# A change to a kernel

A Trainium2 kernel in raw Bass for eight cores. Each change is traced through the code before it is run; then its result is given, and at the end why.

## The inputs

From the reference program:

~~~python
D_MODEL = 1024
BATCH = 1
SEQ = 512
DEPTH = 1
MEM_LEN = 256
HEAD_DIM = 64
N_FOX_HEADS = (D_MODEL // 2) // HEAD_DIM
N_MOBA_HEADS = (D_MODEL // 2) // HEAD_DIM
FOX_WIDTH = N_FOX_HEADS * HEAD_DIM
MOBA_WIDTH = N_MOBA_HEADS * HEAD_DIM
MIX_WIDTH = FOX_WIDTH + MOBA_WIDTH
IN_COLS = 3 * FOX_WIDTH + N_FOX_HEADS + 3 * MOBA_WIDTH
FOX_Q_BLOCK = 128
MOBA_BLOCK = 256
MOBA_TOP_K = 3
MOBA_Q_BLOCK = 32
N_CROSS_HEADS = 4
CROSS_HEAD_DIM = D_MODEL // N_CROSS_HEADS
D_FF = 128 * (-(-(8 * D_MODEL // 3) // 128))
CONV_WIDTH = 3
EPS = 1e-6
kernel_name = "hymba_fox_moba_convffn_layer"
_drawn_inputs = setup_inputs
def setup_inputs(seed: int = 0) -> dict:
    key = jax.random.key(seed)
    ks = jax.random.split(key, 24)
    f32 = jnp.float32
    nrm = lambda k, shape, s: jax.random.normal(k, shape, f32) * s
    gain = lambda k, shape: 1.0 + 0.02 * jax.random.normal(k, shape, f32)
    L = DEPTH
    return {
        "x": jax.random.normal(ks[0], (BATCH, SEQ, D_MODEL), f32),
        "mem": jax.random.normal(ks[1], (BATCH, MEM_LEN, D_MODEL), f32),
        "g_mix": gain(ks[2], (L, D_MODEL)),
        "w_in": nrm(ks[3], (L, D_MODEL, IN_COLS), D_MODEL ** -0.5),
        "b_forget": 3.0 + 0.5 * jax.random.normal(ks[4], (L, N_FOX_HEADS), f32),
        "g_fox": gain(ks[5], (L, FOX_WIDTH)),
        "g_moba": gain(ks[6], (L, MOBA_WIDTH)),
        "w_out": nrm(ks[7], (L, MIX_WIDTH, D_MODEL), MIX_WIDTH ** -0.5),
        "g_cross": gain(ks[8], (L, D_MODEL)),
        "g_mem": gain(ks[9], (L, D_MODEL)),
        "w_q_mem": nrm(ks[10], (L, D_MODEL, D_MODEL), D_MODEL ** -0.5),
        "w_kv_mem": nrm(ks[11], (L, D_MODEL, 2 * D_MODEL), D_MODEL ** -0.5),
        "w_o_mem": nrm(ks[12], (L, D_MODEL, D_MODEL), D_MODEL ** -0.5),
        "g_ffn": gain(ks[13], (L, D_MODEL)),
        "w_up": nrm(ks[14], (L, D_MODEL, 2 * D_FF), D_MODEL ** -0.5),
        "conv_w": nrm(ks[15], (L, CONV_WIDTH, D_FF), CONV_WIDTH ** -0.5),
        "conv_b": nrm(ks[16], (L, D_FF), 0.02),
        "w_down": nrm(ks[17], (L, D_FF, D_MODEL), D_FF ** -0.5),
        "g_final": gain(ks[18], (D_MODEL,)),
    }
def setup_inputs(seed=0):
    import zlib
    import numpy as np
    out = dict(_drawn_inputs(seed))
    spreads = {}
    factors = {'g_fox': 5.136,
     'g_moba': 5.024,
     'g_cross': 8.0,
     'g_mem': 8.0,
     'g_ffn': 4.792,
     'conv_b': 7.341,
     'g_final': 2.907}
    for name, (base, spread) in spreads.items():
        noise = np.random.default_rng([zlib.crc32(name.encode()), seed]).standard_normal(out[name].shape)
        drawn = base * np.exp(spread * noise) if base else spread * noise
        out[name] = __import__('jax').numpy.asarray(drawn.astype(out[name].dtype))
    for name, factor in factors.items():
        out[name] = (out[name] * factor).astype(out[name].dtype)
    return out
~~~

## The kernel

This version passes the check below. Parts that the changes do not touch are left out, as marked.

~~~python
from contextlib import ExitStack, contextmanager
import numpy as np
import concourse.bass as bass
from concourse import mybir
F32 = mybir.dt.float32
F32R = mybir.dt.float32r
I32 = mybir.dt.int32
ALU = mybir.AluOpType
ACT = mybir.ActivationFunctionType
AX_X = mybir.AxisListType.X
P = 128
NCORES = 8
EPS = 1e-6
BIG = 1.0e30
FLT_MAX = 3.0e38
SEQ, D, MEM = 512, 1024, 256
HD = 64
NH = 8
GW = NH * HD
FF = 2816
TAPS = 3
NX, XD = 4, 256
OWN = SEQ // NCORES
CARRY = TAPS - 1
TOK = OWN + CARRY
KT, NT, MT, FT = D // P, SEQ // P, MEM // P, FF // P
NPAIR = GW // P
CH = 1024
NBLK = 6
LAST_F = FF - 512 * (NBLK - 1)
W_IN = 12
MEMK0 = 2 * W_IN
MEMV0 = MEMK0 + KT
WO0 = MEMV0 + 2
MEMV1 = WO0 + 8
WQ0 = MEMV1 + 2
MEMV2 = WQ0 + 8
XO0 = MEMV2 + 4
UP0 = XO0 + 8
DN0 = UP0 + 8 * (NBLK - 1) + 4
NW = DN0 + FT
KQ_ORDER = [[("K", 0), ("K", 1), ("K", 2)] + [("Q", j) for j in range(KT // 2)] + [("K", 3)],
            [("K", p) for p in range(NPAIR)] + [("Q", j) for j in range(KT // 2)]]
def kq_chunk(kind, g, i):
    return W_IN * g + KQ_ORDER[g].index((kind, i))
XO_ORDER = [(j, half) for j in range(NX - 2) for half in range(2)] + \
           [(j, half) for half in range(2) for j in (NX - 2, NX - 1)]
DN_J = FT // 2
DN_ORDER = [(j, half) for j in range(DN_J - 2) for half in range(2)] + \
           [(j, half) for half in range(2) for j in (DN_J - 2, DN_J - 1)]
DN_END = [(DN_J - 1, half) for half in range(2)]
def memv_chunk(c):
    return (MEMV0, MEMV1, MEMV2, MEMV2 + 2)[c]
CUT_CHUNKS = sorted({kq_chunk("K", g, p) for g in range(2) for p in range(NPAIR)} |
                    {W_IN * g + 8 + i for g in range(2) for i in range(4)} | set(range(MEMK0, MEMV0)) |
                    {memv_chunk(c) + i for c in range(4) for i in range(2)} |
                    {UP0 + 8 * b + kk for b in range(NBLK) for kk in range(4)})
DIRECT = set(range(NW)) - set(CUT_CHUNKS)
USE_ORDER = list(range(MEMV0)) + list(range(WO0, WO0 + 8)) + [MEMV0, MEMV0 + 1] + list(range(WQ0, WQ0 + 8)) + \
            [MEMV1, MEMV1 + 1] + list(range(MEMV2, MEMV2 + 2)) + list(range(XO0, XO0 + 4)) + \
            [MEMV2 + 2, MEMV2 + 3] + list(range(XO0 + 4, NW))
USED = [USE_ORDER.index(c) + 1 for c in range(NW)]
def ring_order():
    k3 = kq_chunk("K", 0, 3)
    order = [("xT", 0), ("w", 0)] + [("xT", i) for i in range(1, 4)] + \
            [("w", 1), ("xs", 0), ("xs", 1), ("w", 2), ("xs", 2), ("xs", 3), ("w", 3), ("w", 4), ("w", k3)]
    for c in [c for c in range(5, NW) if c != k3]:
        order += {W_IN + 2: [("ms", 0)], W_IN + 3: [("ms", 1)], W_IN + 4: [("mT", 0)], W_IN + 5: [("mT", 1)]}.get(c, [])
        order.append(("w", c))
    return order
RING = ring_order()
NRING = len(RING)
RPOS = {e: r for r, e in enumerate(RING)}
CUT = [e[0] in ("xT", "mT") or e[0] == "w" and e[1] not in DIRECT for e in RING]
HALVED = (("xT", 0), ("w", 0), ("xT", 1))
def pieces(e):
    return 2 if e[0] == "xT" or e == ("w", 0) else 1
SPLITS = [sum(cut * pieces(e) for e, cut in zip(RING[:r + 1], CUT)) for r in range(NRING)]
SPLITS[0] = SPLITS[1] = SPLITS[2]
ROUNDS = SPLITS
X_PIECE = [1, 3, 4, 5] + [SPLITS[RPOS[("xT", k // 2)]] - 1 + k % 2 for k in range(4, KT)]
W0_PIECE = [2, 6]
SQUARED = [sum(e[0] in ("xs", "ms") for e in RING[:r + 1]) for r in range(NRING)]
RAW = 8
HL = 4
OPENING = {("w", MEMV0 + 1): ("X", 2), ("w", WO0 + 1): ("T", 2), ("w", WO0 + 3): ("K", 4), ("w", WQ0 + 2): ("H", 8),
           ("w", MEMV2 + 2): ("V", 2), ("w", XO0 + 4): ("S", 1), ("w", UP0 + 4): ("G", 2), ("w", UP0 + 8): ("F", 2),
           ("w", UP0 + 16): ("M", 4)}
SLOT_KIND = ["R"] * RAW + [kind for kind, n in OPENING.values() for _ in range(n)]
SLOTS = len(SLOT_KIND)
FIRST_OF = {kind: e for e, (kind, _) in OPENING.items()}
def free_after(e):
    if e[0] != "w":
        return -1
    return USED[e[1]] + 0.5 if e[1] in DIRECT else USED[e[1]] - 3
def ring_slots():
    slots, uses, before = [], [], []
    free, last = {s: s - 2 * RAW for s in range(RAW)}, {}
    n = RAW
    for r, e in enumerate(RING):
        for s in range(n, n + OPENING.get(e, ("", 0))[1]):
            free[s], n = -1, s + 1
        s = min(free, key=lambda s: (free[s], s)) if r >= RPOS[("w", W_IN)] else r % RAW
        before.append(last.get(s))
        last[s] = r
        slots.append(s)
        uses.append(slots.count(s))
        free[s] = free_after(e)
        if SLOT_KIND[s] == "T":
            del free[s]
    return slots, uses, before
SLOT, USE, BEFORE = ring_slots()
def cut_slots():
    slots, last = {}, {}
    for i, c in enumerate(CUT_CHUNKS):
        slots[c] = i % HL
        last[c] = CUT_CHUNKS[i - HL] if i >= HL else None
    return slots, last
CUT_SLOT, CUT_BEFORE = cut_slots()
UNITS = []
for _g in range(2):
    UNITS += [("K", _g, p) for p in range(NPAIR)] + [("V", _g, 0, 0)]
    UNITS += [("V", _g, 0, i) for i in range(1, NT)] + [("V", _g, 1, i) for i in range(NT)]
UNITS += [("MK", m) for m in range(KT)]
UNITS += [("MV", c, i) for c in range(4) for i in range(MT)]
UPOS = {u: n for n, u in enumerate(UNITS)}
HI_UNITS = [sum(u[0] in ("K", "MK") for u in UNITS[:n + 1]) for n in range(len(UNITS))]
K_UNITS = [sum(u[0] in ("K", "MK") for u in UNITS[:n + 1]) for n in range(len(UNITS))]
def next_cut(c):
    return next((n for n in CUT_BEFORE if CUT_BEFORE[n] == c), None)
def last_chunk(u):
    if u[0] == "K":
        return kq_chunk(*u)
    if u[0] == "V" and u[3] == NT - 1:
        return W_IN * u[1] + 8 + 2 * u[2] + 1
    if u[0] == "MK":
        return MEMK0 + u[1]
    if u[0] == "MV" and u[2] == MT - 1:
        return memv_chunk(u[1]) + 1
    return None
PLAIN = [sum(last_chunk(u) is None for u in UNITS[:n + 1]) for n in range(len(UNITS))]
def first_steps():
    pe, ew, late = [], [], []
    seen = RPOS[("w", 2)]
    def cut_chunk(c):
        nonlocal seen
        for r in range(seen + 1, RPOS[("w", c)] + 1):
            if RING[r][0] != "w":
                ew.append(RING[r])
            elif RING[r][1] not in DIRECT:
                ew.append(("W", RING[r][1]))
        seen = max(seen, RPOS[("w", c)])
    def cut_after(c):
        n = next_cut(c)
        if n is not None and n < MEMV1:
            cut_chunk(n)
    def unit(u, chunks=()):
        pe.append(u)
        ew.append(u)
        for c in chunks:
            cut_after(c)
        if u[0] in ("K", "MK"):
            ew.append((u[0] + "L",) + u[1:])
        ew.extend(late)
        late.clear()
    def attend(*steps):
        for s in steps:
            pe.append(s)
            ew.append(s)
            if s[0] == "S":
                ew.append(("N", s[1]))
            if s[0] == "Y":
                late.append(("YS", s[1]))
    def group(g, tail):
        c0 = W_IN * g
        S, T, Y = (lambda t: ("S", 5 * g + t)), (lambda t: ("T", 5 * g + t)), (lambda p: ("Y", NPAIR * g + p))
        if g == 0:
            pe.extend([("K", 0, 1), ("K", 0, 2), ("RX",)] + [("Q", 0, j) for j in range(KT // 2)])
            ew.extend([("RX",), ("K", 0, 0), ("K", 0, 1), ("KL", 0, 0), ("KL", 0, 1)])
            cut_chunk(kq_chunk("K", 0, 3))
            ew.append(("K", 0, 2))
            cut_chunk(W_IN - 4)
            ew.append(("KL", 0, 2))
            cut_chunk(W_IN - 3)
            ew.extend([("C0",), ("QS", 0), ("C1",)])
            unit(("K", 0, 3))
        else:
            for p in range(NPAIR):
                if p >= 2:
                    cut_after(c0 + p)
                unit(("K", g, p))
                if p < len(tail):
                    attend(*tail[p])
                cut_after(c0 + p)
                if p == 2:
                    ew.append(("MN",))
            ew.append(("MS",))
            pe.extend([("Q", g, j) for j in range(KT // 2)])
            cut_after(c0 + 4)
            ew.append(("QS", g))
        ew.append(("QT", g))
        if g:
            cut_after(c0 + 5)
        unit(("V", g, 0, 0))
        if g == 0:
            ew.extend([("C2",), ("C3",)])
        steps = [[S(0)], [S(1)], [T(0), S(2)], [T(1)], [Y(0), S(3)], [T(2)], [T(3), S(4)], [Y(1), T(4)], [Y(2)], [Y(3)]]
        if g == 0:
            steps.insert(0, [])
        for n in range(2 * NT - 1):
            c, i = divmod(n + 1, NT)
            unit(("V", g, c, i), (c0 + 8 + 2 * c, c0 + 9 + 2 * c) if i == NT - 1 else ())
            if (g, n) == (1, 1):
                pe.append(("RM",))
                ew.append(("RM",))
            attend(*steps.pop(0))
            if (g, n) == (0, 0):
                cut_chunk(W_IN - 2)
                cut_chunk(W_IN - 1)
        return steps
    tail = group(1, group(0, []))
    tail = [[tail[0][0]], [tail[0][1]], tail[1], [], tail[2]]
    for m in range(KT):
        unit(("MK", m))
        if m < len(tail):
            attend(*tail[m])
        cut_after(MEMK0 + m)
        if m == KT - 1:
            pe.append(("YN",))
            ew.append(("YN",))
    return pe, ew
def hymba_layer(nc, stream, own, own_t, small, const, g_final, out):
    with ExitStack() as ctx:
        def sb(name, shape, dt=F32):
            return ctx.enter_context(nc.sbuf_tensor(name, shape, dt))
        def sem(name):
            return ctx.enter_context(nc.semaphore(name))
        bank = [ctx.enter_context(nc.psum_tensor(f"bank{b}", [P, 512], F32)) for b in range(8)]
        PJ, SC, PT, YB = bank[0:3], bank[3:5], bank[5:7], bank[7]
        @contextmanager
        def in_turn():
            with ExitStack() as turn_ctx:
                yield lambda name, shape, dt=F32: turn_ctx.enter_context(nc.sbuf_tensor(name, shape, dt))
        raw = sb("raw", [P, 6, CH])
        w_h, w_l = sb("w_h", [P, HL, CH], F32R), sb("w_l", [P, HL, CH], F32R)
        vec = sb("vec", [P, 193])
        cst = sb("cst", [P, 665 + OWN])
        ident = cst[:, 0:P]
        pos, pos_c, keep, ones = cst[:, 128:129], cst[:, 129:130], cst[:, 130:131], cst[:, 136:137]
        h = sb("h", [P, D])
        h_t = sb("h_t", [P, KT, TOK])
        xot = sb("xot", [P, KT, TOK])
        qx_h, qx_l = sb("qx_h", [P, KT, TOK], F32R), sb("qx_l", [P, KT, TOK], F32R)
        y_f = sb("y_f", [P, KT, TOK])
        sq = sb("sq", [P, KT, TOK])
        ones_row = y_f[0:NH, :, :].rearrange("p k t -> p (k t)")[:, 0:SEQ]
        y_sq, y_acc = sq[:, 0, :], sq[:, 1:3, :]
        ones_all = sb("ones_all", [P, P])
        r_q = sb("r_q", [P, TOK])
        nmax = sb("nmax", [P, 4])
        CLOW, CPACK = 32, 48
        ZLOW = 32
        def carried(t, d, hh):
            return t[d, :, 2 * hh:2 * hh + 2]
        def carried_low(t, d, hh):
            return t[d, :, CLOW + 2 * hh:CLOW + 2 * hh + 2]
        def carried_of(t, p):
            return t[:, :, :].rearrange("p a b -> p (a b)")[:, CPACK * p:CPACK * (p + 1)]
        k_s = sb("k_s", [P, 2, SEQ])
        r_spread = k_s[:, 0, :]
        lg = sb("lg", [P, 2, SEQ])
        with ExitStack() as early:
            wf = early.enter_context(nc.sbuf_tensor("wf", [P, KT, ZLOW + NH], F32R))
        pr = sb("pr", [P, 2, SEQ])
        prx = lg[:, :, :].rearrange("p a b -> p (a b)")
        fz = [lg[0:NH, 0, :], lg[0:NH, 1, :], pr[0:NH, 0, :], pr[0:NH, 1, :]]
        minima, sums, inv_s = sb("minima", [P, 16]), sb("sums", [P, 16]), sb("inv_s", [P, 16])
        S_X, S_MEM, S_H1, S_H2, S_FIN = range(5)
        ss, ms, mh, rm = (sb(n, [P, 5, 8]) for n in ("ss", "ms", "mh", "rm"))
        NEWTON = 3
        rs = sb("rs", [P, 5, NEWTON + 1, 8])
        halves = sb("halves", [P, 3])
        r_x, r_g, r_dup = sb("r_x", [P, 1]), sb("r_g", [P, 1]), sb("r_dup", [P, 1])
        with in_turn() as sbt:
            q_f = sbt("q_f", [P, NPAIR, TOK])
            q_h, q_l = sbt("q_h", [P, NPAIR, P], F32R), sbt("q_l", [P, NPAIR, P], F32R)
            qc = sbt("qc", [P, NPAIR, CPACK + 4], F32R)
            c_hl = sbt("c_hl", [P, SEQ], F32R)
            s_low = sbt("s_low", [16, SEQ])
            f_mask, dist = sbt("f_mask", [P, SEQ]), sbt("dist", [P, SEQ])
            fc_mask, mc_bias = sbt("fc_mask", [16, SEQ]), sbt("mc_bias", [16, SEQ])
            m_bias = sbt("m_bias", [P, 2, SEQ])
            pt = sbt("pt", [P, 2, NT, 2 * TOK])
            pc = sbt("pc", [P, NT, 16])
        more_h = sb("more_h", [P, 8, CH])
        with in_turn() as sbt:
            sel = sbt("sel", [P, 528 + CPACK - 16], F32R)
            r_row = sbt("r_row", [P, SEQ + MEM])
        with in_turn() as sbt:
            xp_f = sbt("xp_f", [P, 2 * NX, TOK])
        with in_turn() as sbt:
            gf = sbt("gf", [P, D])[0:OWN, :]
        sb("past_r_row", [P, 1328])
# ... lines 304 to 331 left out
        V_MIX, V_MEM, V_Y, V_CROSS, V_FFN, V_CW, V_CB, V_B, V_WF = 0, 8, 16, 24, 32, 40, 106, 128, 129
        def col(k):
            return vec[:, k:k + 1]
# ... lines 335 to 373 left out
        PE_STEPS, EW_STEPS = first_steps()
        FINAL = (slice(0, 512), slice(512, 768), slice(768, D))
        def flat(t):
            return t[:, :, :].rearrange("p a b -> p (a b)")
        def cut_slot(c):
            return w_h[:, CUT_SLOT[c], :], w_l[:, CUT_SLOT[c], :]
        def w_view(c, kind):
            n = {"F": P, "V": 256, "T": 512}[kind]
            return tuple(w.rearrange("p (k n) -> p k n", n=n) for w in cut_slot(c))
        def unit_done(eng, s):
            c = last_chunk(s)
            if c is None:
                eng.wait_ge(pj_done, PLAIN[UPOS[s]])
            else:
                eng.wait_ge(used, USED[c])
        def chunk_ready(eng, c):
            if c in DIRECT:
                entry_landed(eng, RPOS[("w", c)])
            else:
                eng.wait_ge(split, SPLITS[RPOS[("w", c)]])
        def entry(r):
            s = SLOT[r]
            views = [raw[:, n, :] for n in range(6)] + [more[:, n, :] for n in (6, 7)] + \
                    [more_x[:, n, :] for n in range(2)] + [more_t[:, n, :] for n in range(2)] + \
                    [more[:, n, :] for n in range(4)] + [more_h[:, n, :] for n in range(8)] + \
                    [more[:, n, :] for n in (4, 5)] + [flat(k_s)] + [more_f[:, n, :] for n in (0, 2, 1, 3)] + \
                    [more_m[:, n, :] for n in range(4)]
            return views[s]
        def entry_landed(eng, r):
            eng.wait_ge(landed[SLOT[r]], 16 * USE[r])
        def round_w(act, c):
            r = RPOS[("w", c)]
            entry_landed(act, r)
            if CUT_BEFORE[c] is not None:
                act.wait_ge(used, USED[CUT_BEFORE[c]])
            nc.scalar.activation(cut_slot(c)[0], entry(r), ACT.Copy).then_inc(rounded, 1)
        def cut_w(dve, c):
            r = RPOS[("w", c)]
            dve.wait_ge(rounded, ROUNDS[r])
            o_h, o_l = cut_slot(c)
            nc.vector.tensor_tensor(o_l, entry(r), o_h.bitcast(F32), ALU.subtract).then_inc(split, 1)
        def inv_rms(dve, s, sums_in, rows, n, width, base=None):
            done = 0
            cols = [slice(e, e + 1) for e in range(n)] if n <= 2 else [slice(0, n)]
            def done_step(per_column):
                nonlocal done
                done += per_column * len(cols)
                dve.wait_ge(rms[s], done)
            for e in cols:
                x = sums_in[:, e]
                if base is None:
                    nc.vector.tensor_scalar(ms[0:rows, s, e], x, 1.0 / width, EPS, ALU.mult, ALU.add)\
                      .then_inc(rms[s], 1)
                    nc.vector.tensor_scalar(mh[0:rows, s, e], x, -0.5 / width, -0.5 * EPS, ALU.mult, ALU.add)\
                      .then_inc(rms[s], 1)
                else:
                    nc.vector.scalar_tensor_tensor(out=ms[0:rows, s, e], in0=x, scalar=1.0 / width, in1=base[0],
                                                   op0=ALU.mult, op1=ALU.add).then_inc(rms[s], 1)
                    nc.vector.scalar_tensor_tensor(out=mh[0:rows, s, e], in0=x, scalar=-0.5 / width, in1=base[1],
                                                   op0=ALU.mult, op1=ALU.add).then_inc(rms[s], 1)
            done_step(2)
            for e in cols:
                nc.vector.tensor_scalar(rs[0:rows, s, 0, e].bitcast(I32), ms[0:rows, s, e].bitcast(I32), -0.5,
                                        float(0x5f3759df), ALU.mult, ALU.add).then_inc(rms[s], 1)
            done_step(1)
# ... lines 439 to 454 left out
        RMS_DONE = 3 + 2 * NEWTON
# ... lines 456 to 473 left out
        def over(r, n):
            return r.unsqueeze(1).to_broadcast([P, n, r.shape[-1]])
        def tiles(b, n, w):
            return b[:, 0:n * w].rearrange("p (f t) -> p f t", t=w)
        def half_of(t, half):
            return t[:, 4 * half:4 * half + 4, :]
        def gains(at, half):
            return vec[:, at + 4 * half:at + 4 * half + 4].unsqueeze(2).to_broadcast([P, 4, TOK])
        def rinv(s, e, rows=P):
            return rs[0:rows, s, NEWTON, e:e + 1]
        block = ctx.enter_context(nc.Block())
        @block.sync
        def _(sp):
            sp.dma_start(vec[:, :], small).then_inc(vec_landed, 16)
            for r in range(NRING):
                if BEFORE[r] is not None:
                    if RING[BEFORE[r]][0] in ("xs", "ms"):
                        sp.wait_ge(squared, SQUARED[BEFORE[r]])
                    elif CUT[BEFORE[r]]:
                        sp.wait_ge(split, SPLITS[BEFORE[r]])
                    else:
                        sp.wait_ge(used, USED[RING[BEFORE[r]][1]])
                if RING[r] == FIRST_OF["X"]:
                    sp.wait_ge(used, MEMK0)
# ... lines 498 to 507 left out
                if RING[r] == FIRST_OF["M"]:
                    sp.wait_ge(used, USED[MEMV2 + 3])
                if RING[r] == FIRST_OF["G"]:
                    sp.wait_ge(xs_done, 1)
# ... lines 512 to 518 left out
                else:
                    sp.dma_start(entry(r), stream[r]).then_inc(landed[SLOT[r]], 16)
                if RING[r] == ("xs", 2):
                    sp.dma_start(h[0:TOK, :], own).then_inc(own_landed, 16)
                if RING[r] == ("xs", 3):
                    sp.dma_start(h_t[:, :, :], own_t).then_inc(ownt_landed, 16)
                    sp.dma_start(cst[:, :], const).then_inc(const_landed, 16)
# ... lines 526 to 552 left out
            def slope_bias(p):
                if p >= 2:
                    pool.wait_ge(lg_done, 5 + p)
                nc.gpsimd.tensor_scalar(m_bias[:, p % 2, :], dist[:, :], cst[:, 131 + p:132 + p], None, ALU.mult)\
                  .then_inc(mb_ready, 1)
            slope_bias(0)
            slope_bias(1)
            def put_carried(g, p):
                n = NPAIR * g + p
                pool.wait_ge(pt_put, 5 * g + 1)
                if n >= 2:
                    pool.wait_ge(y_done, n - 1)
                for hh in range(2):
                    nc.gpsimd.tensor_copy(pt[:, n % 2, :, TOK * hh + OWN:TOK * (hh + 1)],
                                          pc[:, :, 4 * p + 2 * hh:4 * p + 2 * hh + 2]).then_inc(pc_put, 1)
            def square_y(n):
                g, p = divmod(n, NPAIR)
                pool.wait_ge(y_out, n + 1)
                if p >= 2:
                    pool.wait_ge(y_summed, (NPAIR - 1) * g + p - 1)
                nc.gpsimd.tensor_tensor(y_acc[:, g, :] if p == 0 else y_sq, y_f[:, n, :], y_f[:, n, :],
                                        ALU.mult).then_inc(y_squared, 1)
                if p == 0:
                    return
                pool.wait_ge(y_squared, n + 1)
                nc.gpsimd.tensor_tensor(y_acc[:, g, :], y_acc[:, g, :], y_sq, ALU.add).then_inc(y_summed, 1)
# ... lines 579 to 595 left out
        def _(act):
# ... lines 597 to 600 left out
            def round_xt(i):
                r = RPOS[("xT", i)]
                for j in range(2):
                    k = 2 * i + j
                    if j == 0 and RING[r] in HALVED:
                        act.wait_ge(half_landed[r], 16)
                    else:
                        entry_landed(act, r)
                    nc.scalar.activation(x_h[:, k, :], entry(r)[:, j * SEQ:(j + 1) * SEQ], ACT.Copy,
                                         scale=col(V_MIX + k)).then_inc(rounded, 1)
                    if k in (0, 3):
                        round_w0(k // 3)
            def round_w0(n):
                if n:
                    entry_landed(act, 1)
                else:
                    act.wait_ge(half_landed[1], 16)
                part_ = slice(512 * n, 512 * (n + 1))
                nc.scalar.activation(cut_slot(0)[0][:, part_], entry(1)[:, part_], ACT.Copy).then_inc(rounded, 1)
            def square_rows(name, i):
                r = RPOS[(name, i)]
                entry_landed(act, r)
                s = S_X if name == "xs" else S_MEM
                if (name, i) == ("xs", 0):
                    act.wait_ge(cleared, 1)
                nc.scalar.activation(entry(r), entry(r), ACT.Square, accum_out=ss[:, s, i:i + 1]).then_inc(squared, 1)
            def round_mt(i):
                r = RPOS[("mT", i)]
                entry_landed(act, r)
                for j in range(4):
                    k = 4 * i + j
                    ins = nc.scalar.activation(m_h[:, k, :], entry(r)[:, j * MEM:(j + 1) * MEM], ACT.Copy,
                                               scale=col(V_MEM + k))
                ins.then_inc(rounded, 1)
            def exp_row(t):
                rows = 16 if t % 5 == 0 else P
                if rows == 16:
                    act.wait_ge(s_done, t + 1)
                    if t:
                        act.wait_ge(lg_done, 1)
                    nc.scalar.activation(s_low[:, :], SC[t % 2][CLOW:CLOW + 16, :], ACT.Copy).then_inc(s_low_put, 1)
                act.wait_ge(lg_done, t + 1)
                if t >= 2:
                    act.wait_ge(pt_turned, t - 1)
                nc.scalar.activation(pr[0:rows, t % 2, :], lg[0:rows, t % 2, :], ACT.Exp, scale=-1.0,
                                     bias=minima[0:rows, t:t + 1], accum_out=sums[0:rows, t:t + 1]).then_inc(p_exp, 1)
            for i in range(4):
                round_xt(i)
            round_w(act, 1)
            square_rows("xs", 0)
            square_rows("xs", 1)
            round_w(act, 2)
            square_rows("xs", 2)
            act.wait_ge(own_landed, 16)
            nc.scalar.activation(junk[0:TOK, :], h[0:TOK, :], ACT.Square, accum_out=ss[0:TOK, S_X, NT:NT + 1])\
              .then_inc(own_squared, 1)
            square_rows("xs", 3)
            act.wait_ge(z_done, 1)
            nc.scalar.activation(fz[1], YB[ZLOW:ZLOW + NH, :], ACT.Copy).then_inc(z_low, 1)
# ... lines 660 to 662 left out
            for s in EW_STEPS:
                kind = s[0]
                if kind == "W":
                    round_w(act, s[1])
                elif kind == "mT":
                    round_mt(s[1])
                elif kind == "ms":
                    square_rows("ms", s[1])
                elif kind == "RX":
                    act.wait_ge(r_turned, 1)
# ... lines 673 to 732 left out
            def square_half(half, ready, n, signal):
                act.wait_ge(ready, n)
                nc.scalar.activation(half_of(sq, half), half_of(h_t, half), ACT.Square).then_inc(signal, 1)
            def mv_put(c, i):
                unit_done(act, ("MV", c, i))
                if (c, i) == (0, 0):
                    act.wait_ge(used, USED[WO0 + 3])
                nc.scalar.activation(vm_f[:, i, 256 * c:256 * (c + 1)], PJ[UPOS[("MV", c, i)] % 3][:, 0:256], ACT.Copy,
                                     scale=rinv(S_MEM, i)).then_inc(vm_put, 1)
            def round_qx(half):
                act.wait_ge(used, USED[WQ0 + 4 * half + 3])
                nc.scalar.activation(half_of(qx_h, half), tiles((SC[1], PT[0])[half], 4, TOK), ACT.Copy).then_inc(qx_hi, 1)
            def xexp(hp):
                act.wait_ge(nmax_ready, hp + 1)
                for j in (2 * hp, 2 * hp + 1):
                    nc.scalar.activation(prx[0:TOK, j * MEM:(j + 1) * MEM], SC[hp][0:TOK, (j % 2) * MEM:(j % 2 + 1) * MEM],
                                         ACT.Exp, scale=r_x[0:TOK, :], bias=nmax[0:TOK, j:j + 1],
                                         accum_out=sums[0:TOK, 10 + j:11 + j]).then_inc(xp_exp, 1)
            def put_xp(hp):
                act.wait_ge(xp_turned, hp + 1)
                nc.scalar.activation(half_of(xp_f, hp), tiles((PT[1], YB)[hp], 4, TOK), ACT.Copy).then_inc(xp_put, 1)
# ... lines 754 to 790 left out
            def g_scale(b):
                act.wait_ge(used, USED[UP0 + 8 * b + 3])
                act.wait_ge(rg_ready, 1)
                if b >= 2:
                    act.wait_ge(g_turned, b - 1)
                w = 512 if b < NBLK - 1 else LAST_F
                nc.scalar.activation(g_tok[0:TOK, b % 2, 0:w], (SC[1], PT[0])[b % 2][0:TOK, 0:w], ACT.Copy,
                                     scale=r_g[0:TOK, :]).then_inc(g_scaled, 1)
            def u_scale(b):
                act.wait_ge(used, USED[UP0 + 8 * b + 7])
                act.wait_ge(rdup_ready, 2)
                if b >= 2:
                    act.wait_ge(u_turned, b - 1)
                nc.scalar.activation(u_tok[:, b % 2, 0:256], (PT[1], YB)[b % 2][:, 0:256], ACT.Copy, scale=r_dup[:, :])\
                  .then_inc(u_scaled, 1)
            def nf(b):
                return 4 if b < NBLK - 1 else LAST_F // P
            def keep_gates(b):
                n = nf(b)
                act.wait_ge(g_turned, b + 1)
                if b >= 2:
                    act.wait_ge(g_conv, b - 1)
                src = tiles(PJ[(0, 2)[b % 2]], n, TOK)
                nc.scalar.activation(g_t[:, b % 2, 0:n, CARRY:TOK], src[:, :, 0:OWN], ACT.Copy).then_inc(g_kept, 1)
                nc.scalar.activation(g_t[:, b % 2, 0:n, 0:CARRY], src[:, :, OWN:TOK], ACT.Copy).then_inc(g_kept, 1)
            def newest_tap(b):
                act.wait_ge(g_kept, 2 * (b + 1))
                if b >= 2:
                    act.wait_ge(hid_ready, b - 1)
                for f in range(nf(b)):
                    ins = nc.scalar.activation(g_c[:, b % 2, f, :], g_t[:, b % 2, f, CARRY:TOK], ACT.Identity,
                                               scale=col(V_CW + 2 * FT + 4 * b + f), bias=col(V_CB + 4 * b + f))
                ins.then_inc(g_tap2, 1)
            def silu(b):
                act.wait_ge(g_conv, b + 1)
                n = nf(b)
                nc.scalar.activation(g_c[:, b % 2, 0:n, :], g_c[:, b % 2, 0:n, :], ACT.Silu).then_inc(g_silu, 1)
# ... lines 828 to 856 left out
        def _(dve):
# ... lines 858 to 861 left out
            def cut_xt(i):
                r = RPOS[("xT", i)]
                for j in range(2):
                    k = 2 * i + j
                    dve.wait_ge(rounded, X_PIECE[k])
                    nc.vector.scalar_tensor_tensor(
                        out=x_l[:, k, :], in0=entry(r)[:, j * SEQ:(j + 1) * SEQ], scalar=col(V_MIX + k),
                        in1=x_h[:, k, :].bitcast(F32), op0=ALU.mult, op1=ALU.subtract).then_inc(split, 1)
                    if k in (0, 3):
                        cut_w0(k // 3)
            def cut_w0(n):
                dve.wait_ge(rounded, W0_PIECE[n])
                part_ = slice(512 * n, 512 * (n + 1))
                o_h, o_l = cut_slot(0)
                nc.vector.tensor_tensor(o_l[:, part_], entry(1)[:, part_], o_h[:, part_].bitcast(F32), ALU.subtract)\
                  .then_inc(split, 1)
            def cut_mt(i):
                r = RPOS[("mT", i)]
                dve.wait_ge(rounded, ROUNDS[r])
                for j in range(4):
                    k = 4 * i + j
                    ins = nc.vector.scalar_tensor_tensor(
                        out=m_l[:, k, :], in0=entry(r)[:, j * MEM:(j + 1) * MEM], scalar=col(V_MEM + k),
                        in1=m_h[:, k, :].bitcast(F32), op0=ALU.mult, op1=ALU.subtract)
                ins.then_inc(split, 1)
            def spread(s, n):
                nc.vector.tensor_copy(r_spread[:, 0:n * P].rearrange("p (i j) -> p i j", i=n),
                                      rs[:, s, NEWTON, 0:n].unsqueeze(2).to_broadcast([P, n, P]))\
                  .then_inc(r_spread_ready, 1)
            def k_cut(s, o_h, o_l, w):
                u = UPOS[s]
                dve.wait_ge(pj_hi, HI_UNITS[u])
                nc.vector.tensor_tensor(o_l, k_s[:, (K_UNITS[u] - 1) % 2, 0:w], o_h.bitcast(F32), ALU.subtract)\
                  .then_inc(pj_free, 1)
            def k_scale(s, w, at):
                u = UPOS[s]
                n = K_UNITS[u] - 1
                unit_done(dve, s)
                dve.wait_ge(r_row_ready, 2 if at else 1)
                if n >= 2:
                    prev = [v for v in UNITS if v[0] in ("K", "MK")][n - 2]
                    dve.wait_ge(pj_free, UPOS[prev] + 1)
                nc.vector.tensor_tensor(k_s[:, n % 2, 0:w], PJ[u % 3][:, 0:w], r_row[:, at:at + w], ALU.mult)\
                  .then_inc(k_scaled, 1)
            def v_cut(s, o_h, o_l, scale):
                u = UPOS[s]
                dve.wait_ge(pj_hi, HI_UNITS[u])
                nc.vector.scalar_tensor_tensor(out=o_l, in0=PJ[u % 3][:, 0:256], scalar=scale, in1=o_h.bitcast(F32),
                                               op0=ALU.mult, op1=ALU.subtract).then_inc(pj_free, 1)
            def logits(t):
# ... lines 912 to 927 left out
                nc.vector.tensor_tensor_reduce(lg[0:rows, t % 2, :], SC[t % 2][0:rows, :], add, 1.0, FLT_MAX,
                                               ALU.add, ALU.min, minima[0:rows, t:t + 1]).then_inc(lg_done, 1)
            nc.vector.memset(ss[:, S_X, :], 1.0).then_inc(cleared, 1)
            nc.vector.memset(ones_row, 1.0)
# ... lines 932 to 944 left out
            for s in EW_STEPS:
# ... lines 946 to 951 left out
                elif kind == "MS":
                    dve.wait_ge(pj_free, UPOS[("K", 1, NPAIR - 1)] + 1)
                    spread(S_MEM, MT)
                elif kind == "mT":
                    cut_mt(s[1])
                elif kind == "C0":
# ... lines 958 to 963 left out
                    dve.wait_ge(f_dve, 2)
                    nc.vector.tensor_scalar(fz[2], fz[3], vec[0:NH, V_B:V_B + 1], 0.0, ALU.add, ALU.min)\
                      .then_inc(f_dve, 1)
                elif kind == "C2":
# ... lines 968 to 984 left out
                elif kind == "QS":
                    g = s[1]
                    dve.wait_ge(used, USED[kq_chunk("Q", g, KT // 2 - 1)])
                    dve.wait_ge(rq_ready, 1)
                    if g == 1:
# ... lines 990 to 1027 left out
            def h1_part(g, half):
                n = 2 * g + half
                dve.wait_ge(used, USED[WO0 + 2 * n + 1])
                t, o = half_of(h_t, half), tiles(tmp[:, half, :], 4, TOK)
                if g == 1:
                    dve.wait_ge(h1_add, half + 1)
                nc.vector.tensor_tensor(o, tiles((SC, PT)[g][half], 4, TOK), over(r_y[:, g * TOK:(g + 1) * TOK], 4), ALU.mult)\
                  .then_inc(h1_scaled, 1)
                dve.wait_ge(h1_scaled, n + 1)
                nc.vector.tensor_tensor(t, t, o, ALU.add).then_inc(h1_add, 1)
            def with_gain(half, ready, n, gain, signal):
                dve.wait_ge(ready, n)
                nc.vector.tensor_tensor(half_of(a_f, half), half_of(h_t, half), gains(gain, half), ALU.mult)\
                  .then_inc(signal, 1)
            def low_qx(half):
                dve.wait_ge(qx_hi, half + 1)
                nc.vector.tensor_tensor(half_of(qx_l, half), tiles((SC[1], PT[0])[half], 4, TOK),
                                        half_of(qx_h, half).bitcast(F32), ALU.subtract).then_inc(qx_lo, 1)
            def xmax(hp):
                dve.wait_ge(xs_done, hp + 1)
                m = minima[0:TOK, 10 + 2 * hp:12 + 2 * hp]
                nc.vector.tensor_reduce(m, SC[hp][0:TOK, :].rearrange("p (a b) -> p a b", a=2), AX_X, ALU.max)\
                  .then_inc(xmax_ready, 1)
                dve.wait_ge(xmax_ready, hp + 1)
                dve.wait_ge(rx_ready, 1)
                nc.vector.tensor_scalar(nmax[0:TOK, 2 * hp:2 * hp + 2], m, r_x[0:TOK, :], -1.0, ALU.mult, ALU.mult)\
                  .then_inc(nmax_ready, 1)
            def norm_xp(hp):
                dve.wait_ge(xp_exp, 2 * hp + 2)
                nc.vector.reciprocal(inv_s[0:TOK, 10 + 2 * hp:12 + 2 * hp], sums[0:TOK, 10 + 2 * hp:12 + 2 * hp])\
                  .then_inc(xinv, 1)
                dve.wait_ge(xinv, hp + 1)
                for j in (2 * hp, 2 * hp + 1):
                    p = prx[0:TOK, j * MEM:(j + 1) * MEM]
                    ins = nc.vector.tensor_scalar(p, p, inv_s[0:TOK, 10 + j:11 + j], None, ALU.mult)
                ins.then_inc(xp_norm, 1)
            def put_ox(hp):
                dve.wait_ge(xv_done, hp + 1)
                nc.vector.tensor_copy(half_of(ox_f, hp), tiles((PT[0], SC[0])[hp], 4, TOK)).then_inc(ox_put, 1)
# ... lines 1067 to 1093 left out
            def h2_part(half):
                dve.wait_ge(used, USED[XO0 + (5, 7)[half]])
                t = half_of(h_t, half)
                nc.vector.tensor_tensor(t, tiles((PT[1], YB)[half], 4, TOK), t, ALU.add).then_inc(h2_add, 1)
# ... lines 1098 to 1106 left out
            def nf(b):
                return 4 if b < NBLK - 1 else LAST_F // P
            def last_u():
                b = NBLK - 1
                dve.wait_ge(u_turned, b - 1)
                dve.wait_ge(g_scaled, b + 1)
                nc.vector.tensor_scalar(u_tok[0:OWN, b % 2, 0:LAST_F], (SC[1], PT[0])[b % 2][0:OWN, LAST_F:2 * LAST_F],
                                        rinv(S_H2, 0, OWN), None, ALU.mult).then_inc(u_scaled, 1)
            def older_taps(b):
                dve.wait_ge(g_tap2, b + 1)
                for tap, signal in ((1, g_tap1), (0, g_conv)):
                    for f in range(nf(b)):
                        o = g_c[:, b % 2, f, :]
                        ins = nc.vector.scalar_tensor_tensor(out=o, in0=g_t[:, b % 2, f, tap:tap + OWN],
                                                             scalar=col(V_CW + tap * FT + 4 * b + f), in1=o,
                                                             op0=ALU.mult, op1=ALU.add)
                    ins.then_inc(signal, 1)
                    if tap:
                        dve.wait_ge(signal, b + 1)
# ... lines 1126 to 1150 left out
            def h_half(half):
                return h[0:OWN, half * 512:(half + 1) * 512]
            def add_packed(half):
                t = h_half(half)
                dve.wait_ge(used, NW - 3 + 2 * half)
                nc.vector.tensor_copy(t[:, 0:256], (SC[1], PT[1])[half][0:OWN, 0:256]).then_inc(o_mid, 1)
            def add_end(n):
                f = FINAL[n]
                dve.wait_ge(o_mid, 1 if n == 0 else 2)
                dve.wait_ge(o_part, 1 if n == 0 else 2)
                t, o = h[0:OWN, f], (YB, PT[0], PJ[1])[n][0:OWN, f.start % 512:(f.stop - 1) % 512 + 1]
                nc.vector.tensor_tensor(t, o, t, ALU.add).then_inc(o_add, 1)
            def gain(n):
                f = slice(256 * n, 256 * (n + 1))
                nc.vector.tensor_tensor(final[:, f], h[0:OWN, f], gf[:, f], ALU.mult).then_inc(gained, 1)
            def column(t, e):
                return t[0:OWN, S_FIN, e:e + 1]
# ... lines 1168 to 1179 left out
            for n in range(2):
                dve.wait_ge(sq3, n + 1)
                for t, w in ((ms, 1.0), (mh, -0.5)):
                    if n == 0:
                        nc.vector.tensor_scalar(column(t, 1), halves[0:OWN, 0:1], w / D, w * EPS, ALU.mult, ALU.add)\
# ... lines 1185 to 1190 left out
            dve.wait_ge(sq3, 3)
            inv_rms(dve, S_FIN, halves[0:OWN, 2:3], OWN, 1, D, (column(ms, 2), column(mh, 2)))
            nc.vector.scalar_tensor_tensor(out=h[0:OWN, 512:D], in0=h[0:OWN, 512:D], scalar=rinv(S_FIN, 0, OWN),
                                           in1=gf[:, 512:D], op0=ALU.mult, op1=ALU.mult).then_inc(final_dve, 1)
        @block.tensor
        def _(pe):
            def mm3(o, sh, sl, mh, ml, start, stop):
                nc.tensor.matmul(o, sl, mh, start=start, stop=False)
                nc.tensor.matmul(o, sh, ml, start=False, stop=False)
                return nc.tensor.matmul(o, sh, mh, start=False, stop=stop)
            def k_tile(c, o, a_h, a_l):
                chunk_ready(pe, c)
                wh, wl = w_view(c, "F")
                for k in range(KT):
                    last = mm3(o, wh[:, k, :], wl[:, k, :], a_h[:, k, :], a_l[:, k, :], k == 0, k == KT - 1)
                last.then_inc(used, 1)
                return last
            def v_tile(c, o, a_h, a_l, t, signal_used):
                for k in range(KT):
                    if k % 4 == 0:
                        chunk_ready(pe, c + k // 4)
                    wh, wl = w_view(c + k // 4, "V")
                    last = mm3(o, a_h[:, k, t], a_l[:, k, t], wh[:, k % 4, :], wl[:, k % 4, :], k == 0, k == KT - 1)
                    if signal_used and k == 3:
                        last.then_inc(used, 1)
                if signal_used:
                    last.then_inc(used, 1)
                return last
            def two_tiles(o, w, a, start, stop):
                for n in range(2):
                    f = slice(n * HD, (n + 1) * HD)
                    ins = nc.tensor.matmul(o[f, :], w[:, f], a, start=start, stop=stop)
                return ins
            def feature_rows(c, o, a, k0, first, last_k, w=TOK):
                chunk_ready(pe, c)
                wt = entry(RPOS[("w", c)]).rearrange("p (k n) -> p k n", n=512)
                for j in range(2):
                    k = k0 + j
                    for f in range(4):
                        ins = two_tiles(o[:, f * w:(f + 1) * w], wt[:, j, f * P:(f + 1) * P], a[:, k, 0:w],
                                        k == first and f == 0, k == last_k and f == 3)
                ins.then_inc(used, 1)
            def turn(o, src, rows):
                return nc.tensor.transpose(o, src, ident[0:rows, 0:rows])
            def turn_r(n, signal):
                pe.wait_ge(r_spread_ready, signal)
                for i in range(n):
                    last = turn(PT[0][:, i * P:(i + 1) * P], r_spread[:, i * P:(i + 1) * P], P)
                if n == NT:
                    last = turn(PT[1][:, 0:TOK], k_s[0:TOK, 1, 0:P], TOK)
                last.then_inc(r_turned, 1)
            def bank_free(u):
                if u >= 3:
                    if UNITS[u - 3][0] in ("K", "MK"):
                        pe.wait_ge(k_scaled, K_UNITS[u - 3])
                    elif UNITS[u - 3][0] == "MV":
                        pe.wait_ge(vm_put, u - 3 - UPOS[("MV", 0, 0)] + 1)
                    else:
                        pe.wait_ge(pj_free, u - 2)
# ... lines 1250 to 1285 left out
            def values(n):
                g, p = divmod(n, NPAIR)
                pe.wait_ge(pt_put, 5 * g + p + 2)
                pe.wait_ge(pc_put, 2 * (n + 1))
                pe.wait_ge(pj_free, UPOS[("V", g, p // 2, NT - 1)] + 1)
                pe.wait_ge(y_out, n)
                for k in range(NT):
                    for hh in range(2):
                        last = nc.tensor.matmul(YB[hh * HD:(hh + 1) * HD, 0:TOK], v_f[:, k, p * P + hh * HD:p * P + (hh + 1) * HD],
                                                pt[:, n % 2, k, hh * TOK:(hh + 1) * TOK], start=k == 0, stop=k == NT - 1)
                last.then_inc(y_done, 1)
            def unit(s):
# ... lines 1298 to 1302 left out
                elif s[0] == "MK":
                    pe.wait_ge(split, SPLITS[RPOS[("mT", 1)]])
                    last = k_tile(MEMK0 + s[1], o[:, 0:MEM], m_h, m_l)
                elif s[0] == "V":
                    _, g, c, i = s
                    last = v_tile(W_IN * g + 8 + 2 * c, o[:, 0:256], x_h, x_l, slice(i * P, (i + 1) * P), i == NT - 1)
                elif s[0] == "MV":
                    _, c, i = s
# ... lines 1311 to 1367 left out
            def wq(half, kk):
                pe.wait_ge(a1_full, kk // 2 + 1)
                feature_rows(WQ0 + 4 * half + kk, (SC[1], PT[0])[half], a_f, 2 * kk, 0, KT - 1)
            def xscores(hp):
                pe.wait_ge(qx_lo, hp + 1)
                for j in (2 * hp, 2 * hp + 1):
                    o = SC[hp][0:TOK, (j % 2) * MEM:(j % 2 + 1) * MEM]
                    for k in (2 * j, 2 * j + 1):
                        last = mm3(o, qx_h[:, k, :], qx_l[:, k, :], km_h[:, k, :], km_l[:, k, :], k == 2 * j, k == 2 * j + 1)
                last.then_inc(xs_done, 1)
            def turn_xp(hp):
                pe.wait_ge(xp_norm, hp + 1)
                for e in range(4):
                    last = turn((PT[1], YB)[hp][:, e * TOK:(e + 1) * TOK],
                                prx[0:TOK, hp * 512 + e * P:hp * 512 + (e + 1) * P], TOK)
                last.then_inc(xp_turned, 1)
            def xvalues(hp):
                pe.wait_ge(xp_put, hp + 1)
                pe.wait_ge(vm_put, 4 * (hp + 1))
                for e in range(4):
                    j = 2 * hp + e // 2
                    f = slice(j * XD + (e % 2) * P, j * XD + (e % 2 + 1) * P)
                    for t in range(MT):
                        last = two_tiles((PT[0], SC[0])[hp][:, e * TOK:(e + 1) * TOK], vm_f[:, t, f],
                                         xp_f[:, 2 * j + t, :], t == 0, t == MT - 1)
                last.then_inc(xv_done, 1)
            def wom(i):
                j, half = XO_ORDER[i]
                pe.wait_ge(ox_put, j // 2 + 1)
                feature_rows(XO0 + i, (PT[1], YB)[half], ox_f, 2 * j, 0, KT - 1)
# ... lines 1398 to 1424 left out
            def own_rows(o, c, own, k0, last_k, first=None):
                chunk_ready(pe, c)
                w = entry(RPOS[("w", c)]).rearrange("p (k n) -> p k n", n=512)
                for j in range(2):
                    k = k0 + j
                    for a in range(2):
                        ins = nc.tensor.matmul(o[a * OWN:(a + 1) * OWN, 0:256], own(k), w[:, j, a * 256:(a + 1) * 256],
                                               start=k == first, stop=k == last_k)
                ins.then_inc(used, 1)
# ... lines 1434 to 1447 left out
            def ups(b):
                c0 = UP0 + 8 * b + 4
                if b >= 2:
                    pe.wait_ge(u_scaled, b - 1)
                for kk in range(4):
                    own_rows((PT[1], YB)[b % 2], c0 + kk, lambda k: a_f[:, k, 0:OWN], 2 * kk, KT - 1, 0)
            def nf(b):
                return 4 if b < NBLK - 1 else LAST_F // P
            def turn_g(b):
                pe.wait_ge(g_scaled, b + 1)
                if b >= 2:
                    pe.wait_ge(g_kept, 2 * (b - 1))
                for f in range(nf(b)):
                    last = turn(PJ[(0, 2)[b % 2]][:, f * TOK:(f + 1) * TOK], g_tok[0:TOK, b % 2, f * P:(f + 1) * P], TOK)
                last.then_inc(g_turned, 1)
            def turn_u(b):
                pe.wait_ge(u_scaled, b + 1)
                if b >= 2:
                    pe.wait_ge(hid_ready, b - 1)
                o = (PJ[1], SC[0])[b % 2]
                for f in range(2):
                    if b < NBLK - 1:
                        last = turn(o[:, f * P:(f + 1) * P], u_tok[:, b % 2, f * P:(f + 1) * P], P)
                    else:
                        last = turn(o[:, f * OWN:(f + 1) * OWN], u_tok[0:OWN, b % 2, f * P:(f + 1) * P], OWN)
                last.then_inc(u_turned, 1)
# ... lines 1474 to 1485 left out
            def residual(half):
                pe.wait_ge((g_scaled, u_scaled)[half], NBLK - 1)
                for kk in (0, 2, 1, 3):
                    a = kk // 2
                    nc.tensor.matmul((SC[1], PT[1])[half][a * OWN:(a + 1) * OWN, (kk % 2) * P:(kk % 2 + 1) * P],
                                     h_t[:, 4 * half + kk, 0:OWN], ident, start=kk % 2 == 0, stop=False)
            residual(0)
            residual(1)
            def down(c):
# ... lines 1495 to 1497 left out
                if (j, half) not in DN_END:
                    own_rows((SC[1], PT[1])[half], DN0 + c, lambda k: hid_f[:, k, :], k0, FT - 3)
                    return
                chunk_ready(pe, DN0 + c)
                w = entry(RPOS[("w", DN0 + c)]).rearrange("p (k n) -> p k n", n=512)
                for n, f in enumerate((slice(0, 256), slice(256, 512)) if half else (slice(0, 512),)):
                    o = (YB, PT[0], PJ[1])[half + n]
# ... lines 1505 to 1517 left out
def _tiles(w, rows, cols):
    a, b = rows
    return w[a * P:b * P, cols[0]:cols[1]].reshape(b - a, P, cols[1] - cols[0]).transpose(1, 0, 2).reshape(P, CH)
# ... lines 1521 to 1528 left out
    def mem_values(c):
        return [_tiles(w_kv, (4 * j, 4 * j + 4), (D + 256 * c, D + 256 * (c + 1))) for j in range(2)]
# ... lines 1531 to 1545 left out
def _constants(core):
# ... lines 1547 to 1564 left out
    c[:, 665:665 + OWN] = np.tile(np.eye(OWN, dtype=np.float32), (2, 1))
    return c
def kernel(x, mem, g_mix, w_in, b_forget, g_fox, g_moba, w_out, g_cross, g_mem, w_q_mem, w_kv_mem, w_o_mem,
# ... lines 1568 to 1570 left out
    x0, m0 = np.asarray(x)[0], np.asarray(mem)[0]
    first = lambda a: np.asarray(a)[0]
    chunks = _weights(first(w_in), first(w_kv_mem), first(w_out), first(w_q_mem), first(w_o_mem), first(w_up),
                      first(w_down))
    xt, mt = x0.T, m0.T
    entry = {"w": lambda i: chunks[i], "xs": lambda i: x0[i * P:(i + 1) * P], "ms": lambda i: m0[i * P:(i + 1) * P],
             "xT": lambda i: _tiles(xt, (2 * i, 2 * i + 2), (0, SEQ)),
             "mT": lambda i: _tiles(mt, (4 * i, 4 * i + 4), (0, MEM))}
    stream = np.ascontiguousarray(np.stack([entry[kind](i) for kind, i in RING]))
    columns = [np.asarray(a).reshape(-1, P) for a in (g_mix, g_mem, g_fox, g_moba, g_cross, g_ffn, conv_w, conv_b)]
# ... lines 1581 to 1589 left out
        before = x0[t0 - CARRY:t0] if core else x0[0:CARRY]
# ... lines 1591 to 1595 left out
    args = [nc.dram_tensor(n, a.shape, F32, kind="ExternalInput").ap() for n, a in in_maps[0].items()]
    out = nc.dram_tensor("out", (OWN, D), F32, kind="ExternalOutput").ap()
# ... lines 1598 to 1601 left out
~~~

## The check

Each version is built for the chip and then run in the instruction-level simulator with its race detector on. The run must end, and the outputs must be finite and agree with the reference within bounds. A version can fail by a data race, a semaphore race, a deadlock, NaN or inf, wrong values, a read of memory that it has not written, or a refusal by the build. The simulator fills memory that was never written with NaN and refuses most reads of bytes that still belong to an earlier tile.

## Change 1, to the kernel above

~~~diff
--- before.py
+++ after.py
@@ -65,7 +65,7 @@
     order = [("xT", 0), ("w", 0)] + [("xT", i) for i in range(1, 4)] + \
             [("w", 1), ("xs", 0), ("xs", 1), ("w", 2), ("xs", 2), ("xs", 3), ("w", 3), ("w", 4), ("w", k3)]
     for c in [c for c in range(5, NW) if c != k3]:
-        order += {W_IN + 2: [("ms", 0)], W_IN + 3: [("ms", 1)], W_IN + 4: [("mT", 0)], W_IN + 5: [("mT", 1)]}.get(c, [])
+        order += {W_IN + 2: [("ms", 0)], W_IN + 3: [("ms", 1)], W_IN + 4: [("mT", 0), ("mT", 1)]}.get(c, [])
         order.append(("w", c))
     return order
 RING = ring_order()
@@ -100,7 +100,7 @@
     for r, e in enumerate(RING):
         for s in range(n, n + OPENING.get(e, ("", 0))[1]):
             free[s], n = -1, s + 1
-        s = min(free, key=lambda s: (free[s], s)) if r >= RPOS[("w", W_IN)] else r % RAW
+        s = min(free, key=lambda s: (free[s], s)) if r >= RPOS[("w", MEMV0)] else r % RAW
         before.append(last.get(s))
         last[s] = r
         slots.append(s)
~~~

### Trace

1. The diff, hunk by hunk.
   - `ring_order`: `("mT", 1)` moves from just before chunk 17 to just before chunk 16, behind `("mT", 0)`. It touches RING, RPOS, SPLITS and the stacking of `stream`.
   - `ring_slots`: the rule `r % RAW` now holds up to `RPOS[("w", MEMV0)]` instead of `RPOS[("w", W_IN)]`. It touches SLOT, USE and BEFORE, hence the `landed` counts and the SP waits.

2. Numbers. W_IN = 12, MEMK0 = 24, MEMV0 = 32, WO0 = 34. Ring positions: w4 12, w7 13, w5 14, w6 15, w8–w11 16–19, w12 20, w13 21, ms0 22, w14 23, ms1 24, w15 25, mT0 26, mT1 27, w16–w31 28–43, w32 44. Only positions 27 and 28 swap contents.

3. Does the host data still match? `stream` is stacked `for kind, i in RING`, and the device reads `stream[r]` with r from the same list. Both sides follow the swap.

4. Do the split counts still match the order of cuts? SPLITS counts cut entries in ring order. `cut_chunk` emits entries in ring order, skipping direct chunks. Chunks 16–19 are Q chunks of group 1 and are in DIRECT, so the cut sequence stays w12, w13, w14, w15, mT0, mT1, w20, with the counts of each unchanged. `EW_STEPS` keeps ms0, ms1, mT0 and mT1 in their places, so ACT and DVE run the same program apart from slot indices.

5. Does the round-robin rule collide with opened slots? The first OPENING key is `("w", MEMV0 + 1)`, chunk 33, after the rule ends. Up to r = 43 only slots 0–7 exist, and `entry` maps them to `raw` 0–5 and `more` 6–7 as before. T slots are deleted only later.

6. Can SP now wait for something that needs a later load? For r = 20..43, BEFORE[r] is r − 8. First trips: w12 waits for w4 used (5); w13 for w7 split; ms0 for w5 used (6); w14 for w6 used (7); ms1 for w8 split; w15 for w9 split; mT0 for w10 split; mT1 for w11 split, whose cut needs w7 used. All belong to group 0 and need no group 1 chunk.

7. Middle trips: w16 waits for w12 split; w17 for w13 split; w18 for ms0 squared; w19 for w14 split; w20 for ms1 squared; w21 for w15 split; w22 for mT0 split; w23 for mT1 split. ACT reaches W20 through `cut_after(12)` after unit K(1,0), with mT0 and mT1 emitted first. W12 to W15 come earlier, after the group 0 V units by `cut_after(8..11)`. So every wait in front of w20's load is met before ACT blocks on w20. For w22 and w23 the needed mT splits precede W20 in the same list.

8. Last trips: w24–w27 wait for w16–w19 used (17–20); w28–w31 wait for w20–w23 split. The list reaches W24 after V(1,0,3), by `cut_after(20)`; PE does the Q units of group 1 before its V units, so used is past 20. W28 follows MK 0, long after W20. No cycle arises.

9. After the rule ends, `free` holds w24–w31 in slots 4,5,6,7,0,1,2,3 with values 22 to 29. Then w32 takes slot 4 and waits for w24 split. Chunk 33 opens X and takes slot 8 after `sp.wait_ge(used, MEMK0)`; w34 takes 9, w35–w36 the T slots, w37–w40 the K slots. w41–w45 take slots 5,6,7,0,1 behind splits of w25–w29, and w56–w57 slots 2,3 behind w30–w31. These MK splits are needed by PE before WO in any case. Lines 498–507 are left out, but they hang on FIRST_OF entries whose positions do not move.

10. Is each slot's reuse ordered against its readers? A cut entry is read by ACT's rounding and DVE's subtract; DVE waits for `rounded` and then increments `split`, which SP awaits. An ms entry is touched by ACT alone, covered by `squared`. A direct chunk is covered by `used`. The next DMA into a slot starts only after that, so `landed[SLOT[r]]` at 16 × USE has one in-flight DMA. The Trainium skill asks for the full 16 and one semaphore per in-flight slot; both hold.

11. Weighing. No buffer grows, no operand changes but for its slot, no count disagrees. The riskiest new accesses are w22 and w23 landing over mT0 and mT1; `sp.wait_ge(split, SPLITS[BEFORE[r]])` closes them. The forecast is that the version should pass.

Verdict before the run: it passes the check (chance of passing: 92 in 100).

### Result

The version passed the check.

## Why change 1 passed

A near version deadlocked:

~~~text
DeadlockException: Deadlock detected!
simulate(): machine quiescent with 38 timeline(s) still parked — deadlock:
  Core 0: ACT waits for SP, SP waits for PE, PE waits for DVE, DVE waits for ACT.
  Core 0: ACT is stuck at I-568 (EventSemaphore, just before kernel.py:411): landed3 (Sem103) is 64 and must be >= 80. SP I-120 (DMACopy, kernel.py:522) would add 16, but SP is stuck at it; 4 more instructions would add to it.
  Core 0: SP is stuck at I-1
~~~

From that version to this one:

~~~diff
--- before.py
+++ after.py
@@ -66,5 +66,5 @@
             [("w", 1), ("xs", 0), ("xs", 1), ("w", 2), ("xs", 2), ("xs", 3), ("w", 3), ("w", 4), ("w", k3)]
     for c in [c for c in range(5, NW) if c != k3]:
-        order += {W_IN + 2: [("ms", 0)], W_IN + 3: [("ms", 1)], W_IN + 4: [("mT", 0)], W_IN + 5: [("mT", 1)]}.get(c, [])
+        order += {W_IN + 2: [("ms", 0)], W_IN + 3: [("ms", 1)], W_IN + 4: [("mT", 0), ("mT", 1)]}.get(c, [])
         order.append(("w", c))
     return order
@@ -91,8 +91,6 @@
 FIRST_OF = {kind: e for e, (kind, _) in OPENING.items()}
 def free_after(e):
-    if e[0] in ("xT", "xs"):
+    if e[0] != "w":
         return -1
-    if e[0] != "w":
-        return W_IN if e[0] == "ms" else USED[W_IN + 8] - 2.5
     return USED[e[1]] + 0.5 if e[1] in DIRECT else USED[e[1]] - 3
 def ring_slots():
@@ -103,5 +101,5 @@
         for s in range(n, n + OPENING.get(e, ("", 0))[1]):
             free[s], n = -1, s + 1
-        s = min(free, key=lambda s: (free[s], s)) if r >= RPOS[("w", W_IN)] else r % RAW
+        s = min(free, key=lambda s: (free[s], s)) if r >= RPOS[("w", MEMV0)] else r % RAW
         before.append(last.get(s))
         last[s] = r
~~~

The weakest place is the slot of w22. `cut_after(c0 + p)` with `p >= 2` puts W22 in `EW_STEPS` ahead of K(1,2), and W23 ahead of K(1,3), while PE reaches the group 1 Q chunks w16 to w19 only after its K units. Ahead of them PE's Y(3) waits for DVE's Y(2) copy, which follows W22 in the list, so w22 may not reuse a slot of w16 to w19.

Here `r % RAW` puts w22 (position 34) behind mT0 (26). w23 (35) falls behind mT1 (27) only because the mT entries are now adjacent; in the old order position 27 is w16. Both mT splits come before W20.

In the near version mT returns 18.5 and ms 12, and `min(free)` gives w22 slot 3, held by w16 (17.5). That is the slot's fifth use, hence `landed3` at 64 of 80. SP waits for `used` 17 from PE, PE for DVE, DVE for ACT's rounding of w22. PE's stop is likely `pe.wait_ge(y_out, n)` in Y(3), since DVE's Y(2) copy follows W22.

The kernel before the change was protected by `return -1` for mT and ms, which left w22 slot 0 behind w14's split. The deciding rule comes from the code: a load may not wait for a `used` count that PE reaches only after that load is cut.

On a chip. No chip run of this version is shown, and a pass in the simulator leaves that open.

The trace in hindsight. The forecast was right. Step 7 decided it: "w22 for mT0 split; w23 for mT1 split", with both splits ahead of W20. Recounted, positions 34 − 8 = 26 and 35 − 8 = 27 hold mT0 and mT1. Step 8's "w24–w27 wait for w16–w19 used (17–20)" also holds, and W24 comes only after V(1,0,3). 

Step 7 did not say that W22 and W23 precede K(1,2) and K(1,3), nor that the old order under `r % RAW` would put w23 behind w16 (not run). Step 9 rested partly on left-out SP waits for the opened slots, and the pass settles that doubt for the simulator.

To carry over. When a change alters which ring slot a load reuses, compare for each load the `used` or `split` count that its DMA awaits with the place in the engines' step lists where that load is first needed. A load cut early must not sit behind a direct chunk that PE reaches only after that load is cut.
